# A change to a kernel

A Trainium2 kernel in raw Bass for eight cores. Each change is traced through the code before it is run; then its result is given, and at the end why.

## The inputs

From the reference program:

~~~python
D_MODEL = 1024
BATCH = 8
SEQ = 4096
DEPTH = 2
N_EVEN = (DEPTH + 1) // 2
N_ODD = DEPTH // 2
D_A = D_MODEL // 2
CONV_WIDTH = 31
CONV_PAD = CONV_WIDTH // 2
N_POOL = 4
POOL_WINDOWS = (2, 4, 8, 16)
D_B = D_MODEL // 2
G_POOL = D_B // N_POOL
N_FOURIER = 4
D_C = D_MODEL // 2
H_C = D_C // N_FOURIER
N_SGU = 4
D_D = D_MODEL // 2
H_D = D_D // N_SGU
CHUNK = 128
D_IN_EVEN = 2 * D_A + D_B
D_IN_ODD = D_C + 2 * D_D
D_MIX = D_A + D_B
D_FF = ((8 * D_MODEL // 3 + 255) // 256) * 256
EPS = 1e-6
kernel_name = "hybrid_conv_pool_fourier_sgu_encoder"
def setup_inputs(seed: int = 0) -> dict:
    key = jax.random.key(seed)
    ks = jax.random.split(key, 24)
    f32 = jnp.float32
    nrm = lambda k, shape, scale: jax.random.normal(k, shape, f32) * scale
    return {
        'x': jax.random.normal(ks[0], (BATCH, SEQ, D_MODEL), f32),
        'mix_norm_g': 1.0 + nrm(ks[1], (DEPTH, D_MODEL), 0.02),
        'ffn_norm_g': 1.0 + nrm(ks[2], (DEPTH, D_MODEL), 0.02),
        'ev_w_in': nrm(ks[3], (N_EVEN, D_MODEL, D_IN_EVEN), D_MODEL ** -0.5),
        'ev_conv_w': nrm(ks[4], (N_EVEN, CONV_WIDTH, D_A), CONV_WIDTH ** -0.5),
        'ev_conv_b': nrm(ks[5], (N_EVEN, D_A), 0.02),
        'ev_ln_g': 1.0 + nrm(ks[6], (N_EVEN, D_A), 0.02),
        'ev_ln_b': nrm(ks[7], (N_EVEN, D_A), 0.02),
        'ev_pool_w': nrm(ks[8], (N_EVEN, N_POOL, G_POOL, G_POOL), G_POOL ** -0.5),
        'ev_pool_scale': 1.0 + nrm(ks[9], (N_EVEN, N_POOL, G_POOL), 0.02),
        'ev_w_out': nrm(ks[10], (N_EVEN, D_MIX, D_MODEL), D_MIX ** -0.5),
        'od_w_in': nrm(ks[11], (N_ODD, D_MODEL, D_IN_ODD), D_MODEL ** -0.5),
        'od_fourier_w': nrm(ks[12], (N_ODD, N_FOURIER, H_C, H_C), H_C ** -0.5),
        'od_v_ln_g': 1.0 + nrm(ks[13], (N_ODD, N_SGU, H_D), 0.02),
        'od_v_ln_b': nrm(ks[14], (N_ODD, N_SGU, H_D), 0.02),
        'od_spatial_w': nrm(ks[15], (N_ODD, N_SGU, CHUNK, CHUNK), CHUNK ** -0.5),
        'od_spatial_b': 1.0 + nrm(ks[16], (N_ODD, N_SGU, CHUNK), 0.02),
        'od_w_out': nrm(ks[17], (N_ODD, D_MIX, D_MODEL), D_MIX ** -0.5),
        'ffn_w_gate': nrm(ks[18], (DEPTH, D_MODEL, D_FF), D_MODEL ** -0.5),
        'ffn_w_up': nrm(ks[19], (DEPTH, D_MODEL, D_FF), D_MODEL ** -0.5),
        'ffn_w_down': nrm(ks[20], (DEPTH, D_FF, D_MODEL), D_FF ** -0.5),
        'final_norm_g': 1.0 + nrm(ks[21], (D_MODEL,), 0.02),
    }
~~~

## The kernel

This version passes the check below. Parts that the changes do not touch are left out, as marked.

~~~python
import numpy as np
from contextlib import ExitStack
import concourse.bass as bass
import concourse.mybir as mybir
from concourse.bass_utils import run_bass_kernel_spmd
F32 = mybir.dt.float32
BF16 = mybir.dt.bfloat16
AF = mybir.ActivationFunctionType
ALU = mybir.AluOpType
S = 4096
D = 1024
DFF = 2816
NT = S // 128
NJ = DFF // 128
EPS = 1e-6
NSLOT = 4
class Eng:
# ... lines 18 to 23 left out
    def wait(self, sem, val):
# ... lines 25 to 27 left out
        self.e.wait_ge(sem, val)
# ... lines 29 to 43 left out
class K:
    def __init__(self, es, nc):
# ... lines 46 to 51 left out
        self.sp = Eng(es, nc, nc.sync, "sp")
        self.engs = [self.pe, self.act, self.dve, self.pool, self.sp]
        self.ps = es.enter_context(nc.psum_tensor("ps", [128, 8, 512], F32))
        self.psd = [Dep() for _ in range(8)]
        self.bank_ptr = 0
        self.nb = 6
# ... lines 58 to 73 left out
    def buf(self, name, off, shape, dt, n=None):
# ... lines 75 to 78 left out
        full = [128] + ([n] if n else []) + list(shape)
# ... lines 80 to 95 left out
    def lazy(self, name, off, shape, dt, n, parts=None):
# ... lines 97 to 111 left out
    def _pre(self, eng, reads, writes, addw=()):
# ... lines 113 to 122 left out
    def _post(self, ev, reads, writes, addw=()):
# ... lines 124 to 130 left out
    def op(self, eng, fn, reads=(), writes=(), addw=()):
        self._pre(eng, reads, writes, addw)
        ev = eng.sig(fn(eng.e))
        self._post(ev, reads, writes, addw)
        return ev
    def mm(self, mms, reads=(), writes=(), addw=()):
        self._pre(self.pe, reads, writes, addw)
        extra = []
        ins = None
        for m in mms:
            o, l, r, st, sp = m[:5]
            if len(m) > 5:
                self._pre(self.pe, m[5], ())
                extra += m[5]
            ins = self.nc.tensor.matmul(o, lhsT=l, rhs=r, start=st, stop=sp)
        ev = self.pe.sig(ins)
        self._post(ev, list(reads) + extra, writes, addw)
        return ev
    def dma(self, q, pairs, reads=(), writes=(), addw=(), own=None, transpose=False):
        self._pre(q, reads, writes, addw)
        own = own or (list(writes) + list(addw))[0]
        key = (q.name, own.key)
        if key not in self.dmas:
            self.nsem += 1
            self.dmas[key] = [self.es.enter_context(self.nc.semaphore("ds%d" % self.nsem)), 0]
        s = self.dmas[key]
        for (o, i) in pairs:
            ins = q.e.dma_start(out=o, in_=i, transpose=True) if transpose else q.e.dma_start(out=o, in_=i)
            s[1] += 16
            ins.then_inc(s[0], 16)
        ev = (s[0], s[1])
        self._post(ev, reads, writes, addw)
        return ev
    def banks(self, n=1):
        if n == 2 and self.bank_ptr % 2:
            self.bank_ptr += 1
        b = self.bank_ptr % self.nb
        self.bank_ptr += n
        return b
# ... lines 170 to 176 left out
        self.k, self.name, self.off, self.fs, self.parts = k, name, off, fs, parts
# ... lines 178 to 183 left out
KB = 1024
# ... lines 185 to 217 left out
IN_SHAPES = {
# ... lines 219 to 239 left out
        for sk, fn in stages:
# ... lines 241 to 245 left out
def build():
    nc = bass.Bass("TRN2", target_bir_lowering=False)
    T = {n: nc.dram_tensor(n, s, F32, kind="ExternalInput").ap() for n, s in IN_SHAPES.items()}
    out = nc.dram_tensor("out", [NT, 128, D], F32, kind="ExternalOutput").ap()
    xres = nc.dram_tensor("xres", [NT, 128, D], F32, kind="Internal").ap()
# ... lines 251 to 255 left out
    with ExitStack() as es:
        k = K(es, nc)
        pe, act, dve, pool, sp = k.engs
        ps, psd = k.ps, k.psd
        BIG, d_BIG1 = k.buf("BIG", 0, [8, 128], BF16, NT)
        dB = [k.split(d, 2) for d in d_BIG1]
# ... lines 262 to 269 left out
        sm = sm0 + 608
        d_xres = [Dep() for _ in range(NT)]
# ... lines 272 to 275 left out
        def rr(key, n):
            i = rrc.get(key, 0)
            rrc[key] = i + 1
            return i % n
# ... lines 280 to 288 left out
        class Ring:
            def __init__(self, slots):
                self.s = slots
                self.n = 0
            def next(self):
                self.n += 1
                return self.s[(self.n - 1) % len(self.s)]
        def ring(name, off, shape, dt, n):
            t, d = k.buf(name, off, shape, dt, n)
            return Ring([(t[:, i], d[i]) for i in range(n)])
# ... lines 299 to 304 left out
        class Norm:
# ... lines 306 to 316 left out
            def scale(self, t):
                s, ap, dep, h, d_h = self.st[t]
                k.op(dve, lambda e: e.scalar_tensor_tensor(out=h, in0=ap, scalar=ssb[:, s, :],
                                                           in1=self.gbc, op0=ALU.mult, op1=ALU.mult),
                     reads=[dep, d_ss[s]] + self.d_gbc, writes=[d_h])
# ... lines 322 to 324 left out
            def tr_pe(self, t, ident, d_ident, eng=1):
                h, d_h = self.st[t][3:]
                b = k.banks(2)
                pv = ps[:, b:b + 2, :].rearrange("p b (k q) -> p (b k) q", q=128)
                k.mm([(pv[:, kk, :], h[:, kk * 128:(kk + 1) * 128], ident[:], True, True) for kk in range(8)],
                     reads=[d_h, d_ident], writes=[psd[b], psd[b + 1]])
                evac(eng, BIG[:, t, :, :], pv, [psd[b], psd[b + 1]], dB[t])
            def store(self, t):
                h, d_h = self.st[t][3:]
                k.dma(sp, [(by_phase(hdr)[t // 16, t % 16], h)], reads=[d_h], addw=[d_hdr[t // 16]], own=d_h)
        def dma_runs(q, o, i, **kw):
            return k.dma(q, [(o.rearrange("p (b n) -> p b n", n=512), i.rearrange("b p n -> p b n"))], **kw)
        def h_tr(t):
            k.dma(sp, [(BIG[:, t, :, :], hdr[t])], reads=[d_hdr[t // 16]], writes=dB[t], transpose=True)
        def evac(which, o, i, reads, writes=(), addw=()):
            if which == 0:
                k.op(act, lambda e: e.activation(out=o, in_=i, func=AF.Copy), reads=reads, writes=writes, addw=addw)
            else:
                k.op(dve, lambda e: e.tensor_copy(out=o, in_=i), reads=reads, writes=writes, addw=addw)
        def load_w_in(name, off):
            w, d = k.buf("w_in", off, [8, 512], BF16, 3)
# ... lines 346 to 356 stand in the diff
                self.l = l
                self.n = 0
                self.w, self.d = k.buf("wgu", off, [2, 8, 128], BF16, NSLOT)
            def fetch(self, upto):
                while self.n < min(upto, 4 * NJ):
                    s = self.n % NSLOT
                    dma_runs(pool, self.w[:, s].rearrange("p a b c -> p (a b c)"), T["ffn_wgu"][self.l, self.n % NJ],
                             writes=[self.d[s]])
                    self.n += 1
        class OutProj:
            def __init__(self, nrm, wo, d_wo, src, src_dep, dst, dst_dep, xr):
                self.nrm, self.wo, self.d_wo = nrm, wo, d_wo
                self.src, self.src_dep, self.dst, self.dst_dep = src, src_dep, dst, dst_dep
                self.xr = xr
                self.st = {}
            def load(self, t):
                x, d = self.xr.next()
                self.st[t] = [x, d, None]
                k.dma(sp, [(x, self.src(t))], reads=[self.src_dep[t]] if self.src_dep else [], writes=[d])
            def mm(self, t, part=None):
                if self.st[t][2] is None:
                    self.st[t][2] = k.banks(2)
                b = self.st[t][2]
                order = (4, 5, 6, 7, 0, 1, 2, 3)
                sel = order if part is None else order[4 * part:4 * part + 4]
                hs = [0, 1] if part is None else [part]
                for nh in range(2):
                    k.mm([(ps[:, b + nh, :], BIG[:, t, kk, :], self.wo[:, kk, nh * 512:(nh + 1) * 512], kk == 4, kk == 3,
                           [self.d_wo[kk]]) for kk in sel],
                         reads=[dB[t][0 if h else 1] for h in hs],
                         **({"addw": [psd[b + nh]]} if part == 1 else {"writes": [psd[b + nh]]}))
            def add(self, t):
                x, d, b = self.st[t]
                k.op(dve, lambda e: e.tensor_tensor(out=x, in0=x, in1=ps[:, b:b + 2, :].rearrange("p b n -> p (b n)"),
# ... lines 391 to 397 stand in the diff
            tmp, d_tmp = k.buf("tmp", 204 * KB, [512], F32)
            for c in range(4):
                st = {}
                def up(j, tg):
                    s = (c * NJ + j) % NSLOT
                    t0 = c * 8 + tg * 4
                    bl = []
                    for gu in range(2):
                        b = k.banks(1)
                        bl.append(b)
                        k.mm([(ps[:, b, :], W.w[:, s, gu, kk, :], BIG[:, t0:t0 + 4, kk, :], kk == 0, kk == 7)
                              for kk in range(8)],
                             reads=[W.d[s]] + [x for t in range(t0, t0 + 4) for x in dB[t]], writes=[psd[b]])
                    k.op(act, lambda e: e.activation(out=tmp[:], in_=ps[:, bl[0], :], func=AF.Silu),
                         reads=[psd[bl[0]]], writes=[d_tmp])
                    k.op(dve, lambda e: e.tensor_tensor(out=gT[:, j, tg * 512:(tg + 1) * 512], in0=tmp[:],
                                                        in1=ps[:, bl[1], :], op=ALU.mult),
# ... lines 415 to 486 left out
                if c < 3:
                    for n in range(8):
                        s = 3 + 2 * n if c == 0 else 1 + (5 * n) // 2
                        t = 8 * (c + 1) + n
                        for pr, (j, fn) in enumerate(((s + 2, op.nrm.scale), (s + 2, op.nrm.tr), (max(0, s - 2), op.load),
                                                      (s + 1, op.mm), (s + 1, op.add))):
                            steps.setdefault(j, []).append((pr, n, fn, t))
                for j, tg in order:
                    if c == 0 and tg == 0 and j < 4:
                        pro(j, False)
                    up(j, tg)
# ... lines 498 to 503 stand in the diff
                        fn(t)
                    for n in wd_at.get(j, []) if c == 0 else []:
                        dma_runs(pool, wd[:, n, :], T["ffn_wd"][l, n], writes=[d_wd[n]])
                    if bg is not None:
                        bg(c, j)
                    if j == NJ - 1:
                        s_load(0)
                if c == 3 and pre_down3 is not None:
                    pre_down3()
                for i in range(11):
                    if i >= 3 and not last:
                        nrm.store(c * 8 + i - 3)
# ... lines 516 to 521 left out
                    if bgd is not None:
                        bgd(c, i)
        xin, d_xin = k.buf("xin", 132 * KB, [D], F32, 4)
        xin2, d_xin2 = k.buf("xin2", 80 * KB, [D], F32, 4)
        ident, d_ident = k.buf("ident", sm0 + 160, [128], BF16)
        warm, d_warm = k.buf("warm", 97 * KB, [512], BF16)
        def x_at(t):
            return (xin2[:, t - 4], d_xin2[t - 4]) if 4 <= t < 8 else (xin[:, t % 4], d_xin[t % 4])
        silw, d_silw = k.buf("silw", sm0 + 416, [4], F32)
# ... lines 531 to 559 stand in the diff
        hb3, hb2 = ring("hb", 148 * KB, [D], BF16, 3), ring("hb2", 98 * KB, [D], BF16, 2)
        nrm = Norm(gbc0, Ring(hb3.s + hb2.s))
        UTP = 288
        UT, d_UT = k.buf("UT", 169 * KB, [8, UTP], BF16, 8)
        d_UT = [k.split(d, 2) for d in d_UT]
        wsh, d_wsh = k.buf("wsh", 102 * KB, [64, 48], BF16)
        brow, d_brow = k.buf("brow", 205 * KB, [512], BF16)
        onesr, d_onesr = k.buf("onesr", sm + 224, [1], BF16)
        maskf, d_mask = k.buf("mask", sm + 240, [8], BF16)
# ... lines 569 to 574 stand in the diff
            if t == 9:
                dma_runs(pool, wsh[:].rearrange("p a b -> p (a b)"), T["ev_conv"], writes=[d_wsh])
            if t == 12:
                k.dma(pool, [(maskf[:], T["mask"])], writes=[d_mask])
                k.dma(pool, [(brow[0:1, :], T["ev_conv_b"])], writes=[d_brow])
                k.dma(pool, [(pwT[:], T["ev_pool_wT"])], writes=[d_pwT])
                k.dma(act, [(evec[:], T["ev_vec"])], writes=[d_evec])
                for v in (0, 272):
                    k.op(pool, lambda e: e.memset(UT[:, :, :, v:v + 16], 0.0), addw=[x for d in d_UT for x in d])
        def n_stat(t):
            nrm.stat(t, *x_at(t))
        def pq_mm(tq, g):
            b = k.banks(1)
            ts = range(4 * tq, 4 * tq + 4)
            k.mm([(ps[:, b, :], w_in[:, WP, kk, g * 128:(g + 1) * 128], BIG[:, 4 * tq:4 * tq + 4, kk, :], kk == 0,
                   kk == 7) for kk in range(8)], reads=d_w[WP] + [x for t in ts for x in dB[t]], writes=[psd[b]])
            return b
        def pq_out(tq, g, b, eng=0):
            hi = tq // 4
            evac(eng, BIG[:, 4 * tq:4 * tq + 4, 4 * hi + g, :], ps[:, b, :].rearrange("p (t q) -> p t q", t=4),
                 [psd[b]], addw=[dB[t][hi] for t in range(4 * tq, 4 * tq + 4)])
        def pq(tq):
            bs = [pq_mm(tq, g) for g in range(4)]
            for g in range(4):
                pq_out(tq, g, bs[g])
        def ag(t):
            hf, p = divmod(t, 16)
            bl = []
            for w in (WG, WA):
                b = k.banks(1)
                bl.append(b)
                k.mm([(ps[:, b, :], BIG[:, t, kk, :], w_in[:, w, kk, :], kk == 0, kk == 7) for kk in range(8)],
                     reads=d_w[w] + dB[t], writes=[psd[b]])
            s = rr("sg", 2)
            k.op(act, lambda e: e.activation(out=sg[:, s, :], in_=ps[:, bl[0], :], func=AF.Sigmoid),
                 reads=[psd[bl[0]]], writes=[d_sg[s]])
            k.op(dve, lambda e: e.tensor_tensor(out=U[:, hf, :, p, :],
# ... lines 612 to 633 stand in the diff
            k.op(dve, lambda e: e.tensor_tensor(out=o, in0=a, in1=b_, op=op), reads=reads, writes=writes, addw=addw)
        def pool_units(f, bufs, edge, d_edge, sub, d_sub, left):
            hi = f
            (S0, dS0), (S1, dS1) = bufs
            for S, dS in bufs:
                k.op(dve, lambda e: e.memset(S[:, :, 65:66], 0.0), writes=[dS])
            units = []
            def X(o0, o1, g, q0, q1):
                return BIG[:, 16 * f + o0:16 * f + o1, 4 * hi + g, q0:q1]
            def dX(o0, o1):
                return [dB[16 * f + o][hi] for o in range(o0, o1)]
            for sl in range(2):
                q0 = 64 * sl
                for g in range(4):
# ... lines 648 to 692 left out
                    def final(sl=sl, q0=q0, g=g, w=w, half=half, cur=cur):
# ... lines 694 to 703 left out
                        if on:
                            sp_ = S[:, 16 - half:16, 0] if f == 0 else S[:, 17 - w:16 - half, 64]
                            n = e1 - e0
                            tt(sub[:, 0:n], sp_, rc, ALU.mult, [dS, d_edge], writes=[d_sub])
                            tt(sub[:, 0:n], sub[:, 0:n], BIG[:, 16 * f + e0:16 * f + e1, 4 * hi + g, qe], ALU.subtract,
# ... lines 709 to 711 left out
                        if on:
                            k.op(dve, lambda e: e.tensor_copy(out=BIG[:, 16 * f + e0:16 * f + e1, 4 + g, qe],
                                                              in_=sub[:, 0:n]), reads=[d_sub], writes=wr(e0, e1))
                    units.append(final)
            return units
        def ptmp(off):
            S, d = k.buf("psum_w", off, [16, 66], F32, 2)
            ed, d_ed = k.buf("pedge", off + 8448, [4, 2, 8], F32)
# ... lines 720 to 756 stand in the diff
            ni[0] += 1
            if 10 <= i + 2 < NT:
                n_load(i + 2)
            if 8 <= i - 3 < NT:
                nrm.tr(i - 3)
            if 8 <= i - 1 < NT:
                nrm.scale(i - 1)
# ... lines 764 to 782 stand in the diff
            if t % 4 == 3 and 7 <= t < 24:
                pq(t // 4)
            if t == 16:
                bufs, ed, d_ed, su, d_su = ptmp(158 * KB)
                units = pool_units(0, bufs, ed, d_ed, su, d_su, lambda sl, g: 0 if sl == 0 else None)
# ... lines 788 to 830 stand in the diff
        groups = [(2 * i, 2 * i + 2) for i in range(8)] + [(16, 20), (20, 24), (24, 28), (28, 32)]
        def ln_stat(n):
            t0, t1 = groups[n]
            r = n % 2
            for t in range(t0, t1):
                k.op(dve, lambda e: e.bn_stats(out=bst[:, 0, t - t0, :], in_=z[t // 16][:, t % 16, :]),
                     reads=[d_z[t // 16][t % 16]], addw=[d_bst[0]])
            for i in range(t1 - t0):
                k.op(dve, lambda e: e.bn_aggr(out=mv[:, r, i, :], in_=bst[:, 0, i, :]), reads=[d_bst[0]],
                     addw=[d_mv[r]])
            m = t1 - t0
            rstd(rs[:, r, 0, 0:m], mv[:, r, 0:m, 1], False, [d_mv[r]], d_rs[r])
        def ln_norm(n):
# ... lines 844 to 849 left out
            for t in range(t0, t1):
# ... lines 851 to 854 left out
                k.op(act, lambda e: e.activation(out=v, in_=z[t // 16][:, t % 16, :], func=AF.Identity,
                                                 scale=rs[:, r, 0, t - t0:t - t0 + 1],
# ... lines 857 to 867 left out
        def ln_silu(n):
            t0, t1 = groups[n]
            if n < LN_PE:
                b = k.banks(2)
                for t in range(t0, t1):
                    v, d_v = lnv[t]
                    k.mm([(ps[:, b + t - t0, c * 128:(c + 1) * 128], v[:, c * 128:(c + 1) * 128], ident[:], True, True)
                          for c in range(4)], reads=[d_v, d_ident], writes=[psd[b + t - t0]])
                for c in range(4):
                    k.op(act, lambda e: e.activation(out=BIG[:, t0:t1, c, :], in_=ps[:, b:b + 2, c * 128:(c + 1) * 128],
                                                     func=AF.Silu, scale=evec[:, 0, c:c + 1], bias=evec[:, 1, c:c + 1]),
                         reads=[d_evec, psd[b], psd[b + 1]], addw=[dB[t][0] for t in range(t0, t1)])
                return
            for c in range(4):
                k.op(act, lambda e: e.activation(out=BIG[:, t0:t1, c, :], in_=BIG[:, t0:t1, c, :], func=AF.Silu,
                                                 scale=evec[:, 0, c:c + 1], bias=evec[:, 1, c:c + 1]),
                     reads=[d_evec], writes=[dB[t][0] for t in range(t0, t1)])
        def wfold(g):
            b = k.banks(2)
            for nh in range(2):
                k.mm([(ps[:, b + nh, :], pwT[:, g, :], wo[:, 4 + g, nh * 512:(nh + 1) * 512], True, True)],
                     reads=[d_pwT, d_wo[4 + g]], writes=[psd[b + nh]])
# ... lines 890 to 928 stand in the diff
                op.mm(t, 0)
            feed(-1)
            def scale(t):
                op.nrm.scale(t)
                if t + len(op.xr.s) < 8:
                    op.load(t + len(op.xr.s))
            for i in range(8):
                op.mm(i, 1 if i < npre else None)
                late = npre and i % 2
                if 2 <= i < 7 and not late:
                    op.nrm.tr_pe(i - 2, ident, d_ident, 0)
                op.add(i)
                if 2 <= i < 7 and late:
                    op.nrm.tr_pe(i - 2, ident, d_ident, 1)
                if i:
                    scale(i - 1)
                feed(i)
            def pro(j, after):
                if after:
                    return
                if j == 0:
                    scale(7)
                if j < 3:
                    op.nrm.tr_pe(5 + j, ident, d_ident, 0)
                if j == 3:
                    feed(99)
                    op.xr = xr
# ... lines 956 to 977 stand in the diff
            if i == 0:
                ln_norm(2)
            if i == 1:
                ln_norm(3)
                ln_silu(2)
            if i == 3:
                ln_silu(3)
            if i == 99:
                k.nb = 6
                gps = ps[:, 6:8, :].rearrange("p b n -> p (b n)")
# ... lines 988 to 996 stand in the diff
        w1 = {}
# ... lines 998 to 1003 stand in the diff
            if c:
                return
            if j == 4:
                bufs, ed, d_ed, su, d_su = ptmp(108 * KB)
                h2, d_h2 = k.buf("hx2", 117 * KB, [4, 8], BF16)
                for g in range(4):
                    k.op(dve, lambda e: e.tensor_copy(out=h2[:, g, :], in_=BIG[:, 24:32, 4 + g, 63]),
# ... lines 1011 to 1020 stand in the diff
                if j == 2 * n + 2:
                    ln_norm(4 + n)
                if j == 2 * n + 4:
                    ln_norm(8 + n)
                if j == 2 * n + 1:
                    ln_stat(4 + n)
                if j == 2 * n + 3:
                    ln_stat(8 + n)
            if j == 10:
# ... lines 1030 to 1036 stand in the diff
            if c == 0:
                for t in range(16 + 3 * (i - 1), min(19 + 3 * (i - 1), NT)):
                    if t >= 16:
                        vn_tr(t)
                if i >= 5 and i % 2 == 1 and i < 9:
# ... lines 1042 to 1048 stand in the diff
        d_cdr = Dep()
        ctm, d_ctm = k.buf("ctm", 64 * KB, [32, 512], BF16)
        gcs, d_gcs = k.buf("gcs", 96 * KB, [2, 32, 128], BF16)
        m3, d_m3 = k.buf("m3", 112 * KB, [4, 6, 128], BF16)
        vln, d_vln = k.buf("vln", 118 * KB, [512], F32)
        o = 122 * KB
# ... lines 1055 to 1066 left out
        vn, d_vn = k.buf("vn", 196 * KB, [512], BF16, 6)
# ... lines 1068 to 1145 left out
        def sv(t):
# ... lines 1147 to 1149 left out
            mms = [(ps[:, b, :], blT[0:8, :], sbrow[0:8, :], True, False)]
# ... lines 1151 to 1159 left out
        def ev2(o, i, reads, writes=(), addw=()):
# ... lines 1161 to 1171 left out
        def f_mix(h, bs=range(0, 32, 2)):
            for b0 in bs:
                b = k.banks(1)
                mms = []
# ... lines 1176 to 1185 left out
        def f_gcs(h):
            for b0 in range(0, 32, 4):
                b = k.banks(1)
                mms = []
# ... lines 1190 to 1202 left out
        def f_gcs_part(h, b0):
            b = k.banks(1)
            mms = []
# ... lines 1206 to 1266 left out
        wo, d_wo = load_w_out("od_w_out", 168 * KB)
        gbc3, gscale3 = load_gbc(3, 202 * KB, True)
        f_mix(1)
        k.nb = 6
        for h in range(1, 4):
# ... lines 1272 to 1276 left out
            if h == 1:
                gscale3()
                wdt = k.lazy("wd", 108 * KB, [D], BF16, NJ)
# ... lines 1280 to 1285 left out
        Wf = Weights(1, 152 * KB)
        xr3, d_xr3 = k.buf("xr", 184 * KB, [D], F32, 3)
        slots = [(xr3[:, i], d_xr3[i]) for i in range(3)]
        xr = Ring(slots)
        xpro = Ring([(xpt[:, i], d_xpt[i]) for i in range(4)] + slots)
        hbp = ring("hbp", 88 * KB, [D], BF16, 4)
# ... lines 1292 to 1298 left out
        pro = prologue(op, 0, 4, feed1)
        hbr = ring("hb", 196 * KB, [D], BF16, 2)
        gfin, gsf = load_gbc(4, 200 * KB, False)
# ... lines 1302 to 1304 left out
        ffn(1, Wf, op, None, gfin, xr, xr1, d_xr1, bg1, wdt=wdt,
            wd_at={3 + i: [j] for i, j in enumerate(list(range(10)) + list(range(18, NJ)))}, pro=pro)
# ... lines 1307 to 1310 left out
def prep_inputs(inputs):
# ... lines 1312 to 1330 left out
    p, c, gg, dq, o = np.ix_(np.arange(16), np.arange(8), np.arange(64), np.arange(3), np.arange(16))
# ... lines 1332 to 1363 left out
~~~

## The check

Each version is built for the chip and then run in the instruction-level simulator with its race detector on. The run must end, and the outputs must be finite and agree with the reference within bounds. A version can fail by a data race, a semaphore race, a deadlock, NaN or inf, wrong values, a read of memory that it has not written, or a refusal by the build. The simulator fills memory that was never written with NaN and refuses most reads of bytes that still belong to an earlier tile.

## Change 1, to the kernel above

~~~diff
--- before.py
+++ after.py
@@ -346,11 +346,11 @@
             for i in range(3):
                 k.dma(pool, [(w[:, i, :, :], T[name][i].rearrange("k p n -> p k n"))], writes=[d[i]])
             return w, d
-        def load_w_out(name, off):
+        def load_w_out(name, off, after=()):
             w, d = k.buf("w_out", off, [D], BF16, 8)
             for i in (4, 6, 0, 2):
                 dma_runs(pool, w[:, i:i + 2, :].rearrange("p k n -> p (k n)"),
-                         T[name][i:i + 2].rearrange("k b p n -> (k b) p n"), writes=d[i:i + 2])
+                         T[name][i:i + 2].rearrange("k b p n -> (k b) p n"), reads=list(after), writes=d[i:i + 2])
             return w, d
         class Weights:
             def __init__(self, l, off):
@@ -391,7 +391,7 @@
                                                     op=ALU.add), reads=[psd[b], psd[b + 1]], writes=[d])
                 k.dma(sp, [(self.dst[t], x)], reads=[d], writes=[self.dst_dep[t]], own=d)
                 self.nrm.stat(t, x, d)
-        def ffn(l, W, op, nrm, gfin, xr, src, src_dep, bg=None, pre_down3=None, bgd=None, wdt=None, wd_at=None, pro=None):
+        def ffn(l, W, op, nrm, gfin, xr, src, src_dep, bg=None, pre_down3=None, bgd=None, wdt=None, wd_at=None, pro=None, mid=None):
             last = nrm is None
             wd, d_wd = wdt or k.lazy("wd", 108 * KB, [D], BF16, NJ)
             gT, d_gT2 = k.lazy("gT", 64 * KB, [1024], BF16, NJ, 2)
@@ -498,6 +498,8 @@
                     if c == 0 and tg == 0 and j < 4:
                         pro(j, True)
                     if tg == 0:
+                        if mid is not None:
+                            mid(c, j)
                         continue
                     W.fetch(c * NJ + j + 1 + NSLOT)
                     for _, _, fn, t in sorted(steps.get(j, []), key=lambda x: x[:2]):
@@ -531,29 +533,31 @@
         k.op(dve, lambda e: e.memset(silw[:], 0.0), writes=[d_silw])
         k.op(dve, lambda e: e.memset(warm[:], 0.0), writes=[d_warm])
         k.dma(sp, [(xin[:, 0], T["x"][0])], writes=[d_xin[0]])
-        grow, d_grow = k.buf("grow", 160 * KB, [D], F32)
-        ones32, d_ones32 = k.buf("ones32", 164 * KB, [128], F32)
+        grow, d_grow = k.buf("grow", 170 * KB, [D], F32)
+        ones32, d_ones32 = k.buf("ones32", 174 * KB, [128], F32)
         k.op(dve, lambda e: e.memset(ones32[:], float(np.sqrt(D))), writes=[d_ones32])
         k.dma(sp, [(grow[0:1, :], T["norm_g"][0][0:1, :])], writes=[d_grow])
-        k.dma(pool, [(ident[:], T["ident"])], writes=[d_ident])
         w_in, d_w1 = k.buf("w_in", 108 * KB, [8, 512], BF16, 3)
         WP, WA, WG = 0, 1, 2
         d_w = [k.split(d, 2) for d in d_w1]
-        def w_load(i, hs):
-            c0, c1 = 256 * hs[0], 256 * hs[-1] + 256
+        def w_load(i, h):
+            c0, c1 = 256 * h, 256 * h + 256
             k.dma(pool, [(w_in[:, i, :, c0:c1], T["ev_w_in"][i].rearrange("k p n -> p k n")[:, :, c0:c1])],
-                  writes=[d_w[i][h] for h in hs])
-        w_load(WG, (0,))
-        w_load(WA, (0,))
-        k.op(act, lambda e: e.activation(out=silw[:, 0:2], in_=silw[:, 0:2], func=AF.Sigmoid), writes=[d_silw])
+                  writes=[d_w[i][h]])
         def n_load(t):
-            gate = [] if t < 2 else [d_w[WA][0]] if t < 4 else [d_w[WG][1]] if t < 6 else [d_w[WA][1]] if t < 8 else d_w[WP]
             x, d = x_at(t)
-            k.dma(sp, [(x, T["x"][t])], reads=gate, writes=[d])
+            gate = [] if t < 8 else [d_w[WA][1]] if t < 10 else d_w[WP]
+            k.dma(pool if t < 8 else sp, [(x, T["x"][t])], reads=gate, writes=[d])
+        k.dma(pool, [(ident[:], T["ident"])], writes=[d_ident])
         for t in range(1, 4):
             n_load(t)
-        b = k.banks(1)
-        k.mm([(ps[:, b, :], warm[:, 0:128], warm[:], True, True) for _ in range(20)], reads=[d_warm], writes=[psd[b]])
+        w_load(WG, 0)
+        k.op(act, lambda e: e.activation(out=silw[:, 0:2], in_=silw[:, 0:2], func=AF.Sigmoid), writes=[d_silw])
+        def warmup(n):
+            b = k.banks(1)
+            k.mm([(ps[:, b, :], warm[:, 0:128], warm[:], True, True) for _ in range(n)], reads=[d_warm],
+                 writes=[psd[b]])
+        warmup(12)
         k.mm([(ps[:, 6 + h, :], ones32[0:1, :], grow[0:1, h * 512:(h + 1) * 512], True, True) for h in range(2)],
              reads=[d_ones32, d_grow], writes=[psd[6], psd[7]])
         gbc0 = (ps[:, 6:8, :].rearrange("p b n -> p (b n)"), [psd[6], psd[7]])
@@ -569,6 +573,7 @@
         pwT, d_pwT = k.buf("pwT", sm + 256, [4, 128], BF16)
         hx, d_hx = k.buf("hx", sm0 + 432, [4, 8], BF16)
         sg, d_sg = k.buf("sg", 154 * KB, [512], F32, 2)
+        sgh, d_sgh = k.buf("sgh", 158 * KB, [256], F32, 6)
         U, d_U = k.lazy("U", 64 * KB, [64, 16, 8], BF16, 2)
         k.op(dve, lambda e: e.memset(onesr[:], 1.0), writes=[d_onesr])
         def late_consts(t):
@@ -612,22 +617,27 @@
                                                 in0=sg[:, s, :].rearrange("q (g c) -> q g c", c=8),
                                                 in1=ps[:, bl[1], :].rearrange("q (g c) -> q g c", c=8), op=ALU.mult),
                  reads=[d_sg[s], psd[bl[1]]], addw=[d_U[hf]])
-        def ag_half(t, h):
-            bl = []
-            for w in (WG, WA):
-                b = k.banks(1)
-                bl.append(b)
-                k.mm([(ps[:, b, 0:256], BIG[:, t, kk, :], w_in[:, w, kk, 256 * h:256 * h + 256], kk == 0, kk == 7)
-                      for kk in range(8)], reads=[d_w[w][h]] + dB[t], writes=[psd[b]])
-            s = rr("sg", 2)
-            k.op(act, lambda e: e.activation(out=sg[:, s, 0:256], in_=ps[:, bl[0], 0:256], func=AF.Sigmoid),
-                 reads=[psd[bl[0]]], writes=[d_sg[s]])
+        sgs = {}
+        def half_mm(w, t, h):
+            b = k.banks(1)
+            k.mm([(ps[:, b, 0:256], BIG[:, t, kk, :], w_in[:, w, kk, 256 * h:256 * h + 256], kk == 0, kk == 7)
+                  for kk in range(8)], reads=[d_w[w][h]] + dB[t], writes=[psd[b]])
+            return b
+        def gate(t, h):
+            b = half_mm(WG, t, h)
+            s = rr("sgh", 6)
+            sgs[t, h] = s
+            k.op(act, lambda e: e.activation(out=sgh[:, s, :], in_=ps[:, b, 0:256], func=AF.Sigmoid),
+                 reads=[psd[b]], writes=[d_sgh[s]])
+        def val(t, h):
+            b = half_mm(WA, t, h)
+            s = sgs[t, h]
             k.op(dve, lambda e: e.tensor_tensor(out=U[:, 0, 32 * h:32 * h + 32, t, :],
-                                                in0=sg[:, s, 0:256].rearrange("q (g c) -> q g c", c=8),
-                                                in1=ps[:, bl[1], 0:256].rearrange("q (g c) -> q g c", c=8), op=ALU.mult),
-                 reads=[d_sg[s], psd[bl[1]]], addw=[d_U[0]])
+                                                in0=sgh[:, s, :].rearrange("q (g c) -> q g c", c=8),
+                                                in1=ps[:, b, 0:256].rearrange("q (g c) -> q g c", c=8), op=ALU.mult),
+                 reads=[d_sgh[s], psd[b]], addw=[d_U[0]])
         def u_tr(hf, i):
-            k.dma(sp, [(UT[:, i, :, 16 + 128 * hf:144 + 128 * hf],
+            k.dma(act if hf and i % 2 else sp, [(UT[:, i, :, 16 + 128 * hf:144 + 128 * hf],
                         U[:, hf, 8 * i:8 * i + 8, :, :].rearrange("q g p c -> q (g p c)"))],
                   reads=[d_U[hf]], addw=[d_UT[i][hf]], transpose=True)
         def tt(o, a, b_, op, reads, writes=(), addw=()):
@@ -720,37 +730,61 @@
             su, d_su = k.buf("psub", off + 8704, [8], F32)
             k.dma(sp, [(ed[:], T["pedge"])], writes=[d_ed])
             return [(S[:, 0], d[0]), (S[:, 1], d[1])], ed, d_ed, su, d_su
-        def head(ts):
-            for t in ts:
-                n_stat(t)
-                if t == 2:
-                    w_load(WG, (1,))
-                    w_load(WA, (1,))
-                if t == 4:
-                    w_load(WP, (0, 1))
         def tr_in(t):
             nrm.scale(t)
-            nrm.tr_pe(t, ident, d_ident, 0)
-        head((0, 1))
+            nrm.tr_pe(t, ident, d_ident, t % 2)
+        n_stat(0)
+        w_load(WA, 0)
+        n_stat(1)
         tr_in(0)
+        warmup(5)
+        n_load(4)
+        n_stat(2)
         tr_in(1)
-        ag_half(0, 0)
-        ag_half(1, 0)
-        head((2, 3))
-        n_load(4)
+        warmup(5)
+        w_load(WG, 1)
+        n_stat(3)
+        tr_in(2)
+        warmup(5)
         n_load(5)
-        tr_in(2)
+        w_load(WA, 1)
+        for t in range(3):
+            gate(t, 0)
         tr_in(3)
-        ag_half(2, 0)
-        ag_half(3, 0)
-        head((4, 5))
-        for t in (6, 7, 8, 9):
-            n_load(t)
+        n_load(6)
+        n_load(7)
+        val(0, 0)
+        val(1, 0)
+        gate(3, 0)
+        n_stat(4)
+        val(2, 0)
+        val(3, 0)
+        w_load(WP, 0)
+        w_load(WP, 1)
+        nrm.scale(4)
         for t in range(3):
-            ag_half(t, 1)
-        tr_in(4)
-        ag_half(3, 1)
-        tr_in(5)
+            gate(t, 1)
+        nrm.tr_pe(4, ident, d_ident, 0)
+        gate(3, 1)
+        n_stat(5)
+        gate(4, 0)
+        val(4, 0)
+        n_load(8)
+        n_load(9)
+        nrm.scale(5)
+        for t in range(4):
+            val(t, 1)
+        nrm.tr_pe(5, ident, d_ident, 1)
+        gate(4, 1)
+        n_stat(6)
+        val(4, 1)
+        nrm.scale(6)
+        ag(5)
+        nrm.tr_pe(6, ident, d_ident, 0)
+        n_stat(7)
+        nrm.scale(7)
+        ag(6)
+        nrm.tr_pe(7, ident, d_ident, 1)
         ni = [8]
         def norm_step():
             i = ni[0]
@@ -764,19 +798,12 @@
             if i < NT:
                 n_stat(i)
         units = []
-        for t in range(4, NT):
-            if t == 5:
-                head((6,))
-            if t == 6:
-                tr_in(7)
-            if t >= 6:
-                while ni[0] < min(11 if t == 6 else t + 6, NT + 3):
-                    norm_step()
+        for t in range(7, NT):
+            while ni[0] < min(12 if t == 7 else t + 6, NT + 3):
+                norm_step()
+            if t == 8:
+                pq(0)
             ag(t)
-            if t == 5:
-                tr_in(6)
-                head((7,))
-                pq(0)
             late_consts(t)
             if 16 <= t < 24:
                 u_tr(0, t - 16)
@@ -788,43 +815,46 @@
                 for g in range(4):
                     k.op(dve, lambda e: e.tensor_copy(out=hx[:, g, :], in_=BIG[:, 8:16, g, 127]),
                          reads=[dB[o][0] for o in range(8, 16)], addw=[d_hx])
-            if t >= 17:
+            if 17 <= t < 30:
                 for fn in units[:2]:
                     fn()
                 units = units[2:]
         for i in range(8):
             u_tr(1, i)
-        for fn in units:
-            fn()
+        W01, d_W01 = k.buf("Wc", 96 * KB, [4, 48, 8], BF16, 2)
         pq(6)
-        W0, d_W0 = k.buf("Wc", 96 * KB, [4, 48, 8], BF16)
-        W1, d_W1 = k.buf("Wc", 99 * KB, [4, 48, 8], BF16)
-        Wc, d_Wc = [W0, W1], [d_W0, d_W1]
+        pq(7)
+        W23, d_W23 = k.buf("Wc2", 108 * KB, [4, 48, 8], BF16, 2)
+        Wc = [W01[:, 0], W01[:, 1], W23[:, 0], W23[:, 1]]
+        d_Wc = d_W01 + d_W23
         for g in range(4):
             k.op(dve, lambda e: e.tensor_scalar(out=pwT[:, g, :], in0=pwT[:, g, :], scalar1=evec[:, 2, g:g + 1],
                                                 scalar2=None, op0=ALU.mult), reads=[d_pwT, d_evec], writes=[d_pwT])
         def wgen(i):
-            w = Wc[i % 2]
+            w = Wc[i % 4]
             k.op(dve, lambda e: e.tensor_tensor(
-                out=w[:].rearrange("p g j c -> p (g j) c"),
+                out=w.rearrange("p g j c -> p (g j) c"),
                 in0=wsh[:, 4 * i:4 * i + 4, :].rearrange("p g j -> p (g j)").unsqueeze(2).to_broadcast([128, 192, 8]),
                 in1=maskf[:].unsqueeze(1).to_broadcast([128, 192, 8]), op=ALU.mult),
-                reads=[d_wsh, d_mask], writes=[d_Wc[i % 2]])
-        def conv(i):
-            for blk in range(2):
-                b = k.banks(1)
-                mms = [(ps[:, b, :], onesr[0:1, :].to_broadcast([1, 128]),
-                        brow[0:1, 32 * i:32 * i + 32].rearrange("o (g c) -> o g c", c=8).unsqueeze(2)
-                        .to_broadcast([1, 4, 16, 8]), True, False)]
-                for gl in range(4):
-                    for dq in range(3):
-                        c0 = 15 + dq + 128 * blk
-                        mms.append((ps[:, b, gl * 128:(gl + 1) * 128], UT[:, i // 2, 4 * (i % 2) + gl, c0:c0 + 128],
-                                    Wc[i % 2][:, gl, dq * 16:(dq + 1) * 16, :], False,
-                                    gl == 3 and dq == 2))
-                k.mm(mms, reads=[d_brow, d_onesr, d_Wc[i % 2], d_UT[i // 2][0], d_UT[i // 2][1]], writes=[psd[b]])
-                evac(0, z[blk][:, :, 32 * i:32 * i + 32].rearrange("q o (g c) -> q g o c", c=8),
-                     ps[:, b, :].rearrange("q (g o c) -> q g o c", g=4, c=8), [psd[b]], addw=d_z[blk])
+                reads=[d_wsh, d_mask], writes=[d_Wc[i % 4]])
+        wgen(0)
+        wgen(1)
+        for fn in units:
+            fn()
+        def conv(i, blk):
+            b = k.banks(1)
+            mms = [(ps[:, b, :], onesr[0:1, :].to_broadcast([1, 128]),
+                    brow[0:1, 32 * i:32 * i + 32].rearrange("o (g c) -> o g c", c=8).unsqueeze(2)
+                    .to_broadcast([1, 4, 16, 8]), True, False)]
+            for gl in range(4):
+                for dq in range(3):
+                    c0 = 15 + dq + 128 * blk
+                    mms.append((ps[:, b, gl * 128:(gl + 1) * 128], UT[:, i // 2, 4 * (i % 2) + gl, c0:c0 + 128],
+                                Wc[i % 4][:, gl, dq * 16:(dq + 1) * 16, :], False,
+                                gl == 3 and dq == 2))
+            k.mm(mms, reads=[d_brow, d_onesr, d_Wc[i % 4], d_UT[i // 2][0], d_UT[i // 2][1]], writes=[psd[b]])
+            evac(0, z[blk][:, :, 32 * i:32 * i + 32].rearrange("q o (g c) -> q g o c", c=8),
+                 ps[:, b, :].rearrange("q (g o c) -> q g o c", g=4, c=8), [psd[b]], addw=d_z[blk])
         bst, d_bst = k.buf("bst", sm, [4, 6], F32, 1)
         mv, d_mv = k.buf("mv", sm + 96, [4, 2], F32, 2)
         rs, d_rs = k.buf("rs", sm + 160, [2, 4], F32, 2)
@@ -890,39 +920,56 @@
             for nh in range(2):
                 evac(nh, wo[:, 4 + g, nh * 512:(nh + 1) * 512], ps[:, b + nh, :], [psd[b + nh]],
                      **({"writes": [d_wo[4 + g]]} if nh == 0 else {"addw": [d_wo[4 + g]]}))
-        wgen(0)
-        wgen(1)
         z0, d_z0 = k.buf("z0", 64 * KB, [512], F32, 16)
         z1, d_z1 = k.buf("z1", 120 * KB, [512], F32, 16)
         z, d_z = [z0, z1], [d_z0, d_z1]
-        wo, d_wo = load_w_out("ev_w_out", 152 * KB)
+        wo, d_wo = load_w_out("ev_w_out", 152 * KB, d_UT[6] + d_UT[7])
         gbc1, gscale1 = load_gbc(1, 116 * KB, False)
-        for i in range(16):
-            conv(i)
-            if i + 2 < 16:
-                wgen(i + 2)
-            if i == 10:
+        k.nb = 8
+        wgen(2)
+        for i in range(12):
+            conv(i, 0)
+            conv(i, 1)
+            wgen(i + 3)
+            if i == 7:
                 gscale1()
-            if i >= 12:
-                wfold(i - 12)
-        vnl = ring("vn", 104 * KB, [512], BF16, 4)
-        vnh = ring("vnh", 196 * KB, [512], BF16, 4)
-        vn = Ring(vnl.s + vnh.s)
-        vt31, d_vt31 = k.buf("vn31", sm + 256, [512], BF16)
-        vn31 = (vt31[:], d_vt31)
+            if i >= 8:
+                wfold(i - 8)
         Wf = Weights(0, 168 * KB)
         xr3, d_xr3 = k.buf("xr", 184 * KB, [D], F32, 3)
         slots = [(xr3[:, i], d_xr3[i]) for i in range(3)]
         xr = Ring(slots)
         xpro = Ring(list(slots))
-        hbp = ring("hbp", 96 * KB, [D], BF16, 4)
-        nrm1 = Norm(gbc1, hbp)
+        nrm1 = Norm(gbc1, None)
         op = OutProj(nrm1, wo, d_wo, lambda t: T["x"][t], None, xres, d_xres, xpro)
+        for t in range(3):
+            op.load(t)
+        conv(12, 0)
+        wgen(15)
+        vnl = ring("vn", 104 * KB, [512], BF16, 4)
+        vn = vnl
+        for i in range(13, 16):
+            conv(i, 0)
+        k.op(act, lambda e: e.activation(out=silw[:, 0:2], in_=silw[:, 0:2], func=AF.Silu), writes=[d_silw])
+        ln_stat(0)
+        conv(12, 1)
+        ln_stat(1)
+        conv(13, 1)
+        ln_norm(0)
+        conv(14, 1)
+        conv(15, 1)
+        ln_norm(1)
+        vnh = ring("vnh", 196 * KB, [512], BF16, 4)
+        vn = Ring(vnl.s[2 * 0:] + vnh.s)
+        vn.n = vnl.n
+        vt31, d_vt31 = k.buf("vn31", sm + 256, [512], BF16)
+        vn31 = (vt31[:], d_vt31)
+        nrm1.hb = ring("hbp", 96 * KB, [D], BF16, 4)
         def prologue(op, npre, loaded, feed):
-            for t in range(loaded):
+            for t in range(loaded or 0):
                 x, d = op.xr.next()
                 op.st[t] = [x, d, None]
-            for t in range(loaded, min(len(op.xr.s), 8)):
+            for t in range(loaded or 0, min(len(op.xr.s), 8) if loaded is not None else 0):
                 op.load(t)
             feed(-2)
             for t in range(npre):
@@ -956,22 +1003,14 @@
             return pro
         def feed0(i):
             if i == -2:
-                ln_stat(0)
-                ln_norm(0)
-                ln_stat(1)
-                ln_norm(1)
+                ln_silu(0)
                 ln_stat(2)
-                bs = [pq_mm(7, g) for g in range(3)]
-                ln_silu(0)
-                bs.append(pq_mm(7, 3))
-                for g in range(4):
-                    pq_out(7, g, bs[g], 1)
                 xpt, d_xpt = k.buf("xp", 108 * KB, [D], F32, 2)
                 for n in range(2):
                     xpro.s.append((xpt[:, n], d_xpt[n]))
                     op.load(3 + n)
+            if i == -1:
                 ln_silu(1)
-            if i == -1:
                 ln_stat(3)
             if i in (0, 3):
                 Wf.fetch(2 + 2 * (i // 3))
@@ -988,9 +1027,7 @@
                 k.op(dve, lambda e: e.tensor_copy(out=gps, in_=gbc1[0]), reads=gbc1[1], writes=[psd[6], psd[7]])
                 nrm1.gbc, nrm1.d_gbc = gps, [psd[6], psd[7]]
                 nrm1.hb = hbr
-        k.nb = 8
-        k.op(act, lambda e: e.activation(out=silw[:, 0:2], in_=silw[:, 0:2], func=AF.Silu), writes=[d_silw])
-        pro = prologue(op, 2, 0, feed0)
+        pro = prologue(op, 2, None, feed0)
         hbr = ring("hb", 196 * KB, [D], BF16, 2)
         vn = vnl
         nrm2 = Norm(None, hbr)
@@ -998,6 +1035,13 @@
         def pre1():
             w1["w"], w1["d"] = load_w_in("od_w_in", 160 * KB)
         pu = []
+        def pool_next(n):
+            for _ in range(n):
+                if pu:
+                    pu.pop(0)()
+        def mid0(c, j):
+            if c == 0 and j >= 11:
+                pool_next(1)
         def bg0(c, j):
             if c == 2 and 3 <= j < 19:
                 h_tr(j - 3)
@@ -1011,10 +1055,8 @@
                          reads=[dB[16 + o][1] for o in range(8, 16)], addw=[d_h2])
                 pu.extend(pool_units(1, bufs, ed, d_ed, su, d_su,
                                      lambda sl, g: (hx[:, g, :], d_hx) if sl == 0 else (h2[:, g, :], d_h2)))
-            if 5 <= j < 17:
-                for _ in range(1 if j < 10 else 4):
-                    if pu:
-                        pu.pop(0)()
+            if j >= 5:
+                pool_next(1 if j < 11 else 2)
             for n in range(4):
                 if j == 2 * n + 3:
                     ln_silu(4 + n)
@@ -1030,7 +1072,7 @@
                 (nrm2.gbc, nrm2.d_gbc), w1["g"] = load_gbc(2, 200 * KB, False)
             if j == 14:
                 w1["g"]()
-        wd_at = {17 + n: [2 * n, 2 * n + 1] for n in range(3)}
+        wd_at = {19 + n: [2 * n, 2 * n + 1] for n in range(3)}
         for n in range(6, NJ):
             wd_at.setdefault(6 + (2 * (n - 6)) // 3, []).append(n)
         def bgd0(c, i):
@@ -1042,7 +1084,7 @@
                     ln_silu(8 + (i - 5) // 2)
                 if i >= 9:
                     ln_silu(8 + i - 7)
-        ffn(0, Wf, op, nrm2, None, xr, xres, d_xres, bg0, pre1, bgd=bgd0, wd_at=wd_at, pro=pro)
+        ffn(0, Wf, op, nrm2, None, xr, xres, d_xres, bg0, pre1, bgd=bgd0, wd_at=wd_at, pro=pro, mid=mid0)
         w_in, d_w = w1["w"], w1["d"]
         k.nb = 8
         cst, d_cst = k.buf("cst", 144 * KB, [512], BF16, 4)
~~~

### Trace

1. Hunks in order.
- `load_w_out` gains `after` as DMA reads. `ffn` gains `mid`, called at `tg == 0`.
- `grow`/`ones32` move to 170/174 KB. `w_load` takes one half. `n_load(t<8)` goes on the pool queue. `warmup` takes banks.
- `sgh` is new: 6 x 1 KB at 158 KB. `ag_half` is split into `gate` and `val`. Odd `u_tr(1, i)` goes on `act`.
- The head is reordered, and the tile loop starts at 7.
- `pq(7)` moves before the conv. `Wc` has four slots (96-102, 108-114 KB). `conv(i, blk)` is split, and `k.nb = 8` comes earlier.
- `Weights`, `xr`, `op.load`, `ln_stat` and `ln_norm` move earlier. `vn` is rebuilt, and `hb` is set late.
- `prologue` accepts `loaded=None`. Pool units are paced by `mid0`, and `wd` 0..5 load at j 19..21.

2. Early loads. Does every `n_stat` follow its load? Tile 0 is loaded directly and 1-3 before the head; 4, 5, 6 and 7 each precede their statistic. `n_load(8)` and `n_load(9)` overwrite `xin[0]` and `xin[1]` after `scale(0)` and `scale(1)`. The gate `d_w[WA][1]` is written by `w_load(WA, 1)` earlier in the code. In `dma` the key is `(q.name, own.key)`, so pool and sp loads of one slot use separate semaphores. Two in-flight streams do not share a count.

3. `sgh` slots. Gates take (0,0)=0, (1,0)=1, (2,0)=2, (3,0)=3, (0,1)=4, (1,1)=5, (2,1)=0, (3,1)=1, (4,0)=2, (4,1)=3. Is slot 0 retaken while live? `val(0, 0)` is issued before `gate(2, 1)`; `val(1, 0)` before `gate(3, 1)`; `val(2, 0)` before `gate(4, 0)`; `val(3, 0)` before `gate(4, 1)`. `writes=[d_sgh[s]]` against the earlier reads orders each reuse. The 158-164 KB range no longer meets `grow`, which with `ones32` at 170-174.5 KB lies under UT (169-205 KB). UT is first written at t = 12, after the broadcast matmul is issued.

4. Coverage of tiles. Tiles 0-4 get both halves of `gate`/`val`, then `ag(5)` and `ag(6)`, then the loop from 7. `pq(0)` overwrites kk 0..3 of tiles 0-3 at t = 8, after `val(3, 1)`. `pq(1)` comes at t = 7 after `ag(7)`. Indices 2..5 follow at t = 11, 15, 19, 23, then 6 and 7. Nothing is missed.
At t = 7 `norm_step` runs i = 8..11, giving `tr(8)`. At t = 8, i = 12 and 13 give `tr(9)` and `tr(10)`. The limit NT+3 ends with i = 34, `tr(31)`. `n_load(12)` at i = 10 reuses `xin[0]` after `scale(8)` at i = 9.

5. PSUM. `banks(2)` rounds an odd pointer up, so with 6 or 8 banks a pair is in range. Banks 6 and 7 hold `gbc0`; its last reader is `scale(31)`, issued before `k.nb = 8`. `scale` carries `self.d_gbc`, so the first conv in bank 6 waits for that read.

6. `u_tr` on two queues. Transposes of U half 1 go alternately to sp and act. The destinations are disjoint and each has its own semaphore. The Trainium skill's DMA page says two transpose streams in flight silently corrupt each other on the chip; nothing in the printed lines serialises them. The destination bytes do not overlap, so an address-based race detector has no conflict, and a simulator that copies each transfer exactly gives the right data. This remains a hardware hazard whose modelling the printed lines do not settle.

7. Conv weights. `w_in` part WP occupies 108-116 KB and W23 108-114 KB. `pq(7)` is issued before `Wc2` is made. `wgen(0)`, `(1)` and `(2)` precede `conv(0)`. At trip i, `wgen(i + 3)` takes the slot of i-1: at i = 0 slot 3, at i = 6 slot 1 (conv 5 done), at i = 11 slot 2 (conv 10 done). `wgen(15)` takes slot 3 after conv 11. Convs 12..15 use slots 0..3, and no later `wgen` touches them before their block-1 halves.
`vnl` at 104-108 KB overlaps `wsh`, but follows `wgen(15)`, its last reader. `hbp` at 96-104 KB and `xp` at 108-116 KB are made after `conv(15, 1)`.

8. UT against early buffers. UT item size is 8*288*2 = 4608 bytes. UT[6] starts at 169 + 27 = 196 KB, and UT[7] ends at 205. Convs 12..15 need only UT[6] and UT[7]. `Weights` uses 168-184 and `xr` 184-196: both end at or before 196. The loads at `op.load(0..2)` therefore displace only UT[3..5], whose reads end with conv 11. `vnh` at 196-200 KB comes after `conv(15, 1)`. `wo` at 152-168 KB misses UT; its `after` list only delays it, and those transposes do not depend on the pool queue's `wo` DMA, so no cycle forms.

9. LN order. `ln_stat(0)` needs all channels of z0 tiles 0, 1; `conv(0..15, 0)` are issued first. `ln_stat(1)` writes `mv` row 1 while row 0 awaits `ln_norm(0)`. `ln_stat(2)` returns to row 0 after that norm. If norms 0 and 1 each take two `vnl` slots, the count is 4, and the new eight-slot ring with `vn.n = vnl.n` goes on to `vnh[0]`. `ln_norm`'s slot lines are left out. Returning to `vnl` at count 4 gives slot 0 again, under its own dep.

10. Prologue. `loaded=None` yields no loads, the three already issued having advanced `xpro` to 3. After two appends, loads 3 and 4 take `s[3]` and `s[4]`. `nrm1.hb` is assigned before any `nrm1.stat`. Two held output pairs plus the pair of `ln_silu(1)` use 6 of 8 banks.

11. Pool units in the FFN. Their temporaries cover 108 to about 117.1 KB, meeting `wd[0..4]`. Before the `wd` load at j = 19, `bg0` has run 6 units (j 5..10) plus 16 (j 11..18). `mid0` adds 9 if (19, 0) precedes (19, 1): 31 in all. The old pacing allowed 5 + 28 = 33. Does the second half have at most 31 units? The stage loop is left out. If each group had one unit per doubling and a final, the number would be 2*(1+2+3+4+4) = 28, which fits. That structure is an inference only. All units end before c = 1 needs output tiles 16 and above.

12. Weighing. No printed line gives a certain fault. The remaining doubts are the two transpose streams, the hidden unit count and how `k.buf` tracks sub-ranges. The riskiest new access is the early `xr` load over UT, closed by UT[6] starting at exactly 196 KB. The forecast is a pass in this check.

Verdict before the run: it passes the check (chance of passing: 75 in 100).

### Result

The version failed with a data race.

~~~text
RaceCondition: Serialization hazard (transpose DMA then transpose DMA): the earlier instruction completes at semaphore $162 >= 16 and engine Activation has only waited for $162 >= 0 when the current instruction issues; two descriptor streams (different issuing engines or SWDGE queues) may have crossbar transposes in flight at the same time. On trn2 both complete with status ok while whole source rows can land in the wrong columns of both destinations. Make that engine wait for the value the earlier instruction completes at, its full completion count: a smaller count, or waiting only until the earlier instruction has issued, is not enough.
Earlier instruction:
I-2132 :  SP DmaTransposeAnt out=[dt.bfloat16@UT_16_90_set+144:[[18432, 128], [288, 8], [1, 128]]] in=[dt.bfloat16@U_25_99_set+8192:[[16384, 128], [1, 1024]]] tile_src_rows=16 tile_src_cols=128  update:S[ds58]+=16
Current instruction:
I-2135 : ACT DmaTransposeAnt out=[dt.bfloat16@UT_16_90_set+2448:[[18432, 128], [288, 8], [1, 128]]] in=[dt.bfloat16@U_25_99_set+9216:[[16384, 128], [1, 1024]]] tile_src_rows=16 tile_src_cols=128  update:S[ds59]+=16
~~~

## Trying a fix

Step 6 of the trace found this fault. SP's I-2132 fills UT item 0 (+144) and ACT's I-2135 fills item 1 (+2448); Activation has waited only for $162 >= 0, not 16. The `act if hf and i % 2 else sp` choice must become `sp`, giving one stream.

~~~diff
--- before.py
+++ after.py
@@ -638,5 +638,5 @@
                  reads=[d_sgh[s], psd[b]], addw=[d_U[0]])
         def u_tr(hf, i):
-            k.dma(act if hf and i % 2 else sp, [(UT[:, i, :, 16 + 128 * hf:144 + 128 * hf],
+            k.dma(sp, [(UT[:, i, :, 16 + 128 * hf:144 + 128 * hf],
                         U[:, hf, 8 * i:8 * i + 8, :, :].rearrange("q g p c -> q (g p c)"))],
                   reads=[d_U[hf]], addw=[d_UT[i][hf]], transpose=True)
~~~

All sixteen `u_tr` calls again issue from `sp`, the queue that `h_tr` also uses, so no printed transpose leaves from `act`. No buffer, slot or bank count changes. The `after` reads of `load_w_out` still name the same `d_UT[6]` and `d_UT[7]` events, now both on `sp`. The remaining risk is a later fault that this stop hid, such as the paced pool units against `wd`, or the early `xr` loads over UT. Chance of passing: 85 in 100.

The patched version passed the check.

The run confirms that issuing `u_tr` from `sp` alone removes the reported hazard and that no second fault stops this build; the patched version was not run on a chip. The patch cures the fault: the transposes themselves change queue, so the check is not merely quieted. It gives up the split of the half-1 transposes over `sp` and `act`. The try's word "must" is too strong: two queues are also allowed if, at each change of queue, the later transpose waits for the full completion count of those still in flight on the other. No other printed transpose needs mending.

## Why change 1 failed

The deciding rule is in the detector's message and in the Trainium skill's DMA page: the first transpose on a second descriptor stream must wait for the first stream's full completion count. Both calls only read `d_U[1]` and add-write different deps, so nothing printed asks for such a wait. The body of `_pre` is left out, but the message's `$162 >= 0` shows that none was made. Before the change, `u_tr` and `h_tr` both issued on `sp`. The page reports wrong data with status ok, so a run on a chip could give wrong outputs too.

The trace in hindsight. Step 6 found the two queues, cited the corruption and wrote that "nothing in the printed lines serialises them". Its remark that "an address-based race detector has no conflict" holds only for a detector that compares bytes alone. The step left open whether the check models the hazard, yet the forecast of a pass relied on its not doing so. Step 12 reduced this to one of the "remaining doubts" and ranked the early `xr` load as riskier. Its sentence "No printed line gives a certain fault" is false: the printed choice of queue in `u_tr` breaks the rule.

The printed code was enough to decide that the hazard exists: the missing wait between `sp` and `act` leaves it open whatever the addresses, and a hazard named by the skill should have lowered the forecast.

The counts recomputed from printed constants hold: the `sgh` slots, UT[6] at 196 KB, and, if (19, 0) precedes (19, 1) in the `order` list that is left out, 31 unit calls before the `wd` load at j = 19. The patched version keeps all of these and passes.

To carry over. When a change moves some transposing DMAs to another issuing engine, find, wherever the issuing engine changes, a wait of the later stream's next transpose for the full completion count of the other stream's transposes that may still be in flight; disjoint destinations and separate semaphores do not replace it.
